# A change to a kernel

A Trainium2 kernel in raw Bass. Each change is traced through the code before it is run; then its result is given, and at the end why.

## The inputs

From the reference program:

~~~python
D_MODEL = 1024
BATCH = 1
SEQ = 256
DEPTH = 2
DEC_BATCH = 1
DEC_SEQ = 64
PAST_LEN = 512
CHUNK = 64
Q_BLOCK = 128
N_MIXERS = 2
N_DIFF_LAYERS = (DEPTH + 1) // 2
N_FOX_LAYERS = DEPTH // 2
DIFF_HEADS = 8
DIFF_HD = D_MODEL // (2 * DIFF_HEADS)
FOX_HEADS = 16
FOX_HD = D_MODEL // FOX_HEADS
N_GROUPS = 4
EXPERTS_PER_GROUP = 4
N_EXPERTS = N_GROUPS * EXPERTS_PER_GROUP
TOP_K_IN_GROUP = 2
D_EXPERT = 512
EPS = 1e-6
NEG_INF = -1e30
kernel_name = 'hybrid_diff_fox_hmoe_stream_step'
~~~

The reference program's inputs, by name, type and shape:

~~~text
x_prompt: float32 [1, 256, 1024]
x_sample: float32 [1, 64, 1024]
cache_diff_k: float32 [1, 1, 512, 8, 128]
cache_diff_v: float32 [1, 1, 512, 8, 128]
cache_fox_k: float32 [1, 1, 512, 16, 64]
cache_fox_v: float32 [1, 1, 512, 16, 64]
cache_fox_logf: float32 [1, 1, 512, 16]
norm_mix: float32 [2, 1024]
norm_ffn: float32 [2, 1024]
diff_w_in: float32 [1, 1024, 3072]
diff_w_out: float32 [1, 1024, 1024]
diff_q_norm: float32 [1, 64]
diff_k_norm: float32 [1, 64]
diff_lambda_q1: float32 [1, 64]
diff_lambda_k1: float32 [1, 64]
diff_lambda_q2: float32 [1, 64]
diff_lambda_k2: float32 [1, 64]
diff_subln: float32 [1, 128]
fox_w_in: float32 [1, 1024, 4112]
fox_b_f: float32 [1, 16]
fox_w_out: float32 [1, 1024, 1024]
fox_q_norm: float32 [1, 64]
fox_k_norm: float32 [1, 64]
moe_w_group: float32 [2, 1024, 4]
moe_b_group: float32 [2, 4]
moe_w_expert: float32 [2, 1024, 16]
moe_b_expert: float32 [2, 16]
moe_w_gate: float32 [2, 16, 1024, 512]
moe_w_up: float32 [2, 16, 1024, 512]
moe_w_down: float32 [2, 16, 512, 1024]
~~~

## The kernel

This version passes the check below. Parts that the changes do not touch are left out, as marked.

~~~python
from contextlib import ExitStack
import math
import numpy as np
import concourse.bass as bass
from concourse import mybir
F32 = mybir.dt.float32
F32R = mybir.dt.float32r
I32 = mybir.dt.int32
ALU = mybir.AluOpType
ACT = mybir.ActivationFunctionType
AX = mybir.AxisListType.X
P = 128
D = 1024
SEQ, DEC, PAST = 256, 64, 512
TILES = 3
TOK = TILES * P
KB = D // P
HD = 64
PAIRS = D // P
FOX_HEADS = 16
GROUPS, PER_GROUP, EXPERTS = 4, 4, 16
F = 512
EPS = 1e-6
SCALE = HD ** -0.5
CHUNK = 64
CAP = 128
LAMBDA_INIT = 0.8 - 0.6 * math.exp(0.0)
ROWS = [128, 128, 64]
# ... lines 29 to 34 left out
OUT_BLOCKS = D // F
BASE_IN, BASE_OUT, BASE_MOE = [0, 0], [0, 0], [0, 0]
_n = 0
for _l in range(2):
    BASE_IN[_l] = _n
    BASE_OUT[_l] = BASE_IN[_l] + 2 * IN_BLOCKS[_l]
# ... lines 41 to 49 left out
C_ID, C_IOTA, C_TRI, C_BEFORE, C_AFTER, C_ONE = (i * P for i in range(6))
# ... lines 51 to 76 left out
class Unit:
    def __init__(self, base, i, g=0):
        n = base + i
        self.slot, self.hslot, self.static = n % RAW, n % HI, n
        self.n = g * PER_LOOP + n
        self.arrivals = g * (16 * PER_LOOP // RAW) + 16 * (n // RAW + 1)
def build(nc, A):
    with ExitStack() as ctx:
        S = lambda name: ctx.enter_context(nc.semaphore(name))
# ... lines 86 to 102 left out
        before = cst[:, C_BEFORE:C_BEFORE + P]
        after = cst[:, C_AFTER:C_AFTER + P]
        ones = cst[:, C_ONE:C_ONE + P]
# ... lines 106 to 138 left out
        flag = sb("flag", [1, 8], I32)
        region = at[0]
        hT_hi = sb("hT_hi", [P, KB, TOK], F32R, offset=region)
        hT_lo = sb("hT_lo", [P, KB, TOK], F32R, offset=region + 12288)
        oT_hi = sb("oT_hi", [P, KB, TOK], F32R, offset=region)
        oT_lo = sb("oT_lo", [P, KB, TOK], F32R, offset=region + 12288)
# ... lines 145 to 157 left out
        low_out = sb("low_out", [DEC, 2, F], offset=at[0])
# ... lines 159 to 165 left out
        off_hi = sb("off_hi", [FOX_HEADS, 832], F32R, offset=gain_at)
# ... lines 167 to 185 left out
        h2 = sb("h2", [P, TILES, D])
        h2_hi = sb("h2_hi", [P, TILES, D], F32R)
# ... lines 188 to 207 left out
        total = rt(1)
        t16 = rt(48)
        ps = ctx.enter_context(nc.psum_tensor("ps", [P, 8, 512], F32))
# ... lines 211 to 220 left out
        def link(eng, which, ins):
            chain[which] += 1
            s = dve_chain if which == "dve" else pool_chain
            ins.then_inc(s, 1)
            eng.wait_ge(s, chain[which])
        per_layer = dict(
            sq0=3, rstd0=3, h_ready0=3, tr0=6, hi0=6, lo0=6, proj_done=12, low_moved=6, low_added=6, qk_sq=12, qk_ms=12, qk_r=4, qk_n1=12,
            qk_normed=12, qk_tr=12, qk_evac=12, v_copied=6, g_done=0, k_stored=16 * 2 * TILES, v_stored=16 * TILES,
            k_loaded0=64, k_loaded1=64, v_loaded0=64, v_loaded1=64,
# ... lines 230 to 236 stand in the diff
        BEFORE = [{name: l * n for name, n in per_layer.items()} for l in range(2)]
        OV = [{name: S(f"{name}{l}") for name in ("flag_ready", "over_load", "over_used", "over_act", "over_hid", "over_tr",
                                                  "over_ht", "over_done", "over_x")} for l in range(2)]
        fox = {name: S(f"fox_{name}") for name in ("wf_loaded", "lp_loaded", "wf_hi", "wf_lo", "f_done", "f_z", "f_exp",
                                                   "logf_ready", "logf_stored", "heads_ready", "off_done", "off_hi", "off_lo")}
# ... lines 242 to 273 left out
        def acc(b, t):
            return ps[:, 3 * (b % 2) + t, :]
# ... lines 276 to 283 left out
        def wait_sum(eng, B, name, base, b, t):
            if t < TILES - 1:
                eng.wait_ge(L[name], B[name] + 2 * b + t + 1)
            else:
                eng.wait_ge(units_used, Unit(base, 2 * b + 1).n + 1)
# ... lines 289 to 454 left out
        def _(act):
            A_ = nc.scalar.activation
            def split_hi(U):
                act.wait_ge(raw_ready[U.slot], U.arrivals)
                if U.static >= HI:
                    act.wait_ge(units_used, U.n - HI + 1)
                A_(w_hi[:, U.hslot, :], w_raw[:, U.slot, :], ACT.Copy).then_inc(hi_ready, 1)
# ... lines 462 to 464 left out
            for l in range(2):
                B = BEFORE[l]
                for t in range(TILES):
# ... lines 468 to 473 left out
                    A_(h[:, t, :], x[:, t, :], ACT.Square, accum_out=ss[:, t:t + 1]).then_inc(L["sq0"], 1)
                if l == 0:
                    split_slab(0, 0)
                for i in range(2 * TILES):
                    t, half = divmod(i, 2)
                    act.wait_ge(L["tr0"], B["tr0"] + i + 1)
                    dst, src = hi_part(hT_hi, i)
                    A_(dst, src, ACT.Copy).then_inc(L["hi0"], 1)
                split_slab(BASE_IN[l], 1)
                if l == 1:
                    act.wait_ge(fox["wf_loaded"], 16)
                    A_(w_f_hi[:, :, :], w_f[:, :, :], ACT.Copy).then_inc(fox["wf_hi"], 1)
                def evacuate_qk(b):
                    for t in range(TILES):
                        i = 3 * b + t
                        act.wait_ge(L["qk_tr"], B["qk_tr"] + i + 1)
                        bank = ps[:, 6 + i % 2, :].rearrange("p (k n) -> p k n", k=4)
                        pr = slice(4 * (b % 2), 4 * (b % 2) + 4)
                        if b < 2 and t < 2:
                            A_(qT[:, pr, t * P:(t + 1) * P], bank, ACT.Copy).then_inc(L["qk_evac"], 1)
                        elif b < 2:
                            act.wait_ge(L["q_zeroed"], B["q_zeroed"] + 1)
                            A_(q_diag[0:HD, pr, 0:DEC], bank[0:HD, :, 0:DEC], ACT.Copy)
                            A_(q_diag[HD:P, pr, DEC:P], bank[HD:P, :, 0:DEC], ACT.Copy).then_inc(L["qk_evac"], 1)
                        else:
                            n = ROWS[t]
                            A_(kT_new[:, pr, t * P:t * P + n], bank[:, :, 0:n], ACT.Copy).then_inc(L["qk_evac"], 1)
                for b in range(IN_BLOCKS[l]):
                    kind = in_kind(b)
                    split_hi(Unit(BASE_IN[l], 2 * b + 4))
                    for t in range(TILES):
                        wait_sum(act, B, "proj_done", BASE_IN[l], b, t)
                        n, src = ROWS[t], acc(b, t)
                        if t == 2:
                            if b == 0:
                                act.wait_ge(L["tr0"], B["tr0"] + 2 * TILES)
                            elif 2 <= b <= 5:
                                act.wait_ge(L["qk_n1"], B["qk_n1"] + 3 * (b - 2) + 3)
# ... lines 512 to 517 stand in the diff
                            if b >= 2:
                                act.wait_ge(L["qk_tr"], B["qk_tr"] + 3 * (b - 2) + t + 1)
                            A_(qk[0:n, b % 2, t, :], src[0:n, :], ACT.Square).then_inc(L["qk_sq"], 1)
                        elif kind == "v":
                            A_(v_new[0:n, t, (b - 4) * F:(b - 3) * F], src[0:n, :], ACT.Copy).then_inc(L["v_copied"], 1)
                        else:
                            if b == 6 and t == 0:
# ... lines 525 to 536 stand in the diff
                        A_(lf[:, 2, :], lf[:, 1, :], ACT.Exp, scale=-1.0).then_inc(fox["f_exp"], 1)
                    if l == 0 and b == 4:
                        act.wait_ge(lam_dots, 2)
                        A_(lamw[:, 2:4], lamw[:, 0:2], ACT.Exp).then_inc(lam_exps, 1)
                def alibi(p):
                    if p >= 2:
                        act.wait_ge(L["max_done"], B["max_done"] + 3 * (p - 2) + 3)
                    A_(bias[:, p % 2, :], dist[:, :], ACT.Copy, scale=2.0 ** -(p + 1)).then_inc(L["bias_ready"], 1)
                def square_head(j, p, t):
                    act.wait_ge(L["o_done"], B["o_done"] + j + 1)
                    if j >= 2:
                        act.wait_ge(L["o_sqd"], B["o_sqd"] + j - 1)
                    A_(o_sq[:, j % 2, :], o[:, t, p * P:(p + 1) * P], ACT.Square, accum_out=ms[0][:, j:j + 1]).then_inc(L["o_sqd"], 1)
                def past_keys(p):
                    act.wait_ge(L["past_tr"], B["past_tr"] + p + 1)
                    A_(kT_past[:, p % 2, :], ps[:, 5, :], ACT.Copy).then_inc(L["past_ev"], 1)
# ... lines 553 to 559 left out
                def copy_dT(j, p, t):
# ... lines 561 to 564 left out
                    if t < 2:
                        n = KEYS[t] * (1 if l == 0 else 2)
                        A_(dT[:, j % 2, 0:n], bank[:, 0:n], ACT.Copy).then_inc(L["dT_copied"], 1)
                    else:
                        A_(dT[:, j % 2, 0:4 * q], bank[:, 0:4 * q], ACT.Copy)
                        A_(dT[0:DEC, j % 2, 4 * q:5 * q], new_keys_T(j, l), ACT.Copy).then_inc(L["dT_copied"], 1)
# ... lines 571 to 593 left out
                for i in range(2 * TILES):
                    t, half = divmod(i, 2)
                    act.wait_ge(L["o_tr"], B["o_tr"] + i + 1)
                    dst, src = hi_part(oT_hi, i)
                    A_(dst, src, ACT.Copy).then_inc(L["o_hi"], 1)
                def move_out(b):
                    wait_sum(act, B, "out_done", BASE_OUT[l], b, 2)
                    A_(low_out[:, b, :], acc(b, 2)[DEC:P, :], ACT.Copy).then_inc(L["low_out_moved"], 1)
# ... lines 602 to 604 left out
                split_hi(Unit(BASE_OUT[l], 6))
                for t in range(TILES):
                    if t == 2:
                        move_out(1)
                    act.wait_ge(L["x_mid"], B["x_mid"] + TILES + t + 1)
                    if t == 0:
                        act.wait_ge(L["k_stored"], B["k_stored"] + 16 * 2 * TILES)
                        act.wait_ge(L["v_stored"], B["v_stored"] + 16 * TILES)
# ... lines 613 to 626 stand in the diff
                    wait_matrix(act, l, order, ("g", e), g)
                    if order is not FIRST:
                        act.wait_ge(L["hid_done"], B["hid_done"] + g * 4 + e)
                    A_(act_g[:, :], ps[:, 0, :], ACT.Silu).then_inc(L["silu_done"], 1)
                def hidden_hi(e, g):
                    act.wait_ge(L["hT_done"], B["hT_done"] + g * 4 + e + 1)
                    A_(hidT_hi[:, :, :].rearrange("p k n -> p (k n)"), ps[:, 2, :], ACT.Copy).then_inc(L["hT_hi"], 1)
                def gathered_hi(g):
                    for i in range(2):
                        act.wait_ge(L["gathered"], B["gathered"] + g * 2 + i + 1)
                        A_(xT_hi[:, 4 * i:4 * i + 4, :].rearrange("p k n -> p (k n)"), ps[:, 5 + i, :], ACT.Copy).then_inc(L["x_hi"], 1)
                def moe_round(order, g):
                    last = order is LAST
                    for m, (kind, e) in enumerate(order):
# ... lines 641 to 652 left out
                        if (kind, e) == ("d", 3):
                            wait_matrix(act, l, order, ("d", 3), g)
                            for i in range(2):
                                A_(y_hi[:, i * F:(i + 1) * F], ps[:, 3 + i, :], ACT.Copy).then_inc(L["y_hi"], 1)
# ... lines 657 to 661 left out
                act.wait_ge(L["logit_sb"], B["logit_sb"] + 2)
                A_(e2, dv, ACT.Exp).then_inc(L["gexp"], 1)
# ... lines 664 to 669 left out
                act.wait_ge(OV[l]["flag_ready"], 1)
                flag_v = act.value_load(flag[0:1, 0:1])
                with act.If(flag_v > 0):
                    with act.Fori(0, EXPERTS) as e:
                        for t in range(TILES):
                            act.wait_ge(OV[l]["over_used"], e * 18 + 6 * t + 3)
                            A_(act_g[:, :], ps[:, 0, :], ACT.Silu).then_inc(OV[l]["over_act"], 1)
                            act.wait_ge(OV[l]["over_tr"], e * TILES + t + 1)
                            A_(over_hT[:, :], ps[:, 2, :], ACT.Copy).then_inc(OV[l]["over_ht"], 1)
                            act.wait_ge(OV[l]["over_x"], e * TILES + t + 1)
        @block.tensor
        def _(pe):
            mm, tr = nc.tensor.matmul, nc.tensor.transpose
            def split_mm(out, a_hi, a_lo, b_hi, b_lo, start, stop):
                mm(out, a_hi, b_hi, start=start, stop=False)
                mm(out, a_hi, b_lo, start=False, stop=False)
                return mm(out, a_lo, b_hi, start=False, stop=stop)
            def unit_parts(U, n):
# ... lines 688 to 707 stand in the diff
                            free(b, t)
                        for k in range(4):
                            kb = 4 * half + k
                            ts = slice(t * P, (t + 1) * P)
                            if t < 2:
                                ins = split_mm(acc(b, t), a_hi[:, kb, ts], a_lo[:, kb, ts], hi[:, k, :], lo[:, k, :],
                                               start=(kb == 0), stop=(kb == KB - 1))
                            else:
                                mm(acc(b, t), a_hi[:, kb, ts], hi[:, k, :], start=(kb == 0), stop=False)
                                ins = mm(acc(b, t), a_hi[:, kb, ts], lo[:, k, :], start=False, stop=(kb == KB - 1))
                        if half == 1 and t < TILES - 1:
                            ins.then_inc(L[done], 1)
                    ins.then_inc(units_used, 1)
# ... lines 721 to 727 stand in the diff
                        for kb in range(KB):
                            ts = slice(t * P, (t + 1) * P)
                            out = ps[:, 7, t * 16:(t + 1) * 16]
                            mm(out, hT_hi[:, kb, ts], w_f_hi[:, kb, :], start=(kb == 0), stop=False)
                            if t < 2:
                                mm(out, hT_lo[:, kb, ts], w_f_hi[:, kb, :], start=False, stop=False)
                            else:
                                mm(out[0:DEC, :], hT_hi[:, kb, 2 * P + DEC:3 * P], w_f_hi[:, kb, :], start=False, stop=False)
                            ins = mm(out, hT_hi[:, kb, ts], w_f_lo[:, kb, :], start=False, stop=(kb == KB - 1))
                    ins.then_inc(fox["f_done"], 1)
                def key_offsets():
                    pe.wait_ge(fox["logf_ready"], 1)
                    pe.wait_ge(fox["lp_loaded"], 16)
# ... lines 741 to 750 left out
                    ins.then_inc(fox["off_done"], 1)
                def free_in(b, t):
# ... lines 753 to 759 left out
                def transpose_qk(b):
                    for t in range(TILES):
# ... lines 762 to 765 left out
                        elif l == 1:
                            pe.wait_ge(fox["off_lo"], 2)
                        n = ROWS[t]
                        for k in range(4):
# ... lines 770 to 776 stand in the diff
                        key_offsets()
                    if 1 <= b <= 4:
                        transpose_qk(b - 1)
# ... lines 780 to 841 left out
                def values(j, p, t):
                    pe.wait_ge(L["dT_copied"], B["dT_copied"] + j + 1)
                    if j >= 1:
                        pe.wait_ge(L["o_done"], B["o_done"] + j)
# ... lines 846 to 870 left out
                if l == 1:
                    pe.wait_ge(fox["heads_ready"], 1)
                scores(*its[0])
                scores(*its[1])
                for j, p, t in its:
# ... lines 876 to 878 left out
                        scores(*its[j + 2])
                    probs_T(j, p, t)
                    if j >= 1:
# ... lines 882 to 897 stand in the diff
                ins.then_inc(L["logits"], 1)
                pe.wait_ge(L["onehot"], B["onehot"] + 1)
                ohv = oh
# ... lines 901 to 910 stand in the diff
                    for i in range(2):
                        for k in range(4):
                            kb = 4 * i + k
                            for t in range(TILES):
                                for part, src in enumerate((h2_hi, h2_lo)):
                                    ins = mm(ps[:, 5 + i, k * P:(k + 1) * P], src[:, t, kb * P:(kb + 1) * P], pick[:, t, :],
# ... lines 917 to 924 left out
                def into(m, bank, g):
                    for half in range(2):
                        U = Unit(BASE_MOE[l], 2 * m + half, g)
# ... lines 928 to 934 left out
                def down(m, e, g):
                    pe.wait_ge(L["hT_lo"], B["hT_lo"] + g * 4 + e + 1)
                    for half in range(2):
                        U = Unit(BASE_MOE[l], 2 * m + half, g)
# ... lines 939 to 954 left out
                def back(g):
                    pe.wait_ge(L["y_lo"], B["y_lo"] + g * 2 + 2)
                    for i in range(2 * TILES):
# ... lines 958 to 962 left out
                        mm(ps[:, BACK[i], :], pickT[:, t, :], y_lo[:, cs], start=False, stop=True).then_inc(L["back_done"], 1)
                def moe_round(order, g):
                    last = order is LAST
                    for m, (kind, e) in enumerate(order):
# ... lines 967 to 978 left out
                            gather(g + 1)
                            slots(g + 1)
                        if (kind, e) == ("d", 2):
# ... lines 982 to 987 stand in the diff
                slots(0)
                into(1, 1, 0)
                with pe.Fori(0, GROUPS - 1) as g:
                    moe_round(ORDER, g)
                moe_round(LAST, GROUPS - 1)
                pe.wait_ge(OV[l]["flag_ready"], 1)
                flag_v = pe.value_load(flag[0:1, 0:1])
                with pe.If(flag_v > 0):
                    pe.sem_inc(OV[l]["over_used"], 1)
                    with pe.Fori(0, EXPERTS) as e:
                        for t in range(TILES):
# ... lines 999 to 1001 left out
                            for j in range(4):
                                pe.wait_ge(OV[l]["over_load"], e * 288 + 16 * (6 * t + j + 1))
# ... lines 1004 to 1007 left out
                                ins.then_inc(OV[l]["over_used"], 1)
                            pe.wait_ge(OV[l]["over_hid"], e * TILES + t + 1)
                            for k in range(4):
                                ins = tr(ps[:, 2, k * P:(k + 1) * P], hid[:, k * P:(k + 1) * P], ident)
                            ins.then_inc(OV[l]["over_tr"], 1)
                            pe.wait_ge(OV[l]["over_ht"], e * TILES + t + 1)
                            for j in range(2):
                                pe.wait_ge(OV[l]["over_load"], e * 288 + 16 * (6 * t + 4 + j + 1))
# ... lines 1016 to 1020 left out
                                ins.then_inc(OV[l]["over_used"], 1)
                            pe.wait_ge(OV[l]["over_x"], e * TILES + t + 1)
        @block.vector
        def _(dve):
            v = nc.vector
            def split_lo(U):
                dve.wait_ge(hi_ready, U.n + 1)
                v.tensor_tensor(w_lo[:, U.slot, :], w_raw[:, U.slot, :], w_hi[:, U.hslot, :].bitcast(F32), ALU.subtract).then_inc(lo_ready, 1)
            def split_slab(base, k, g=0):
                for half in range(2):
                    split_lo(Unit(base, 2 * k + half, g))
            def norm(B, rstd_name, which, l, dst, done):
                for t in range(TILES):
                    dve.wait_ge(L[rstd_name], B[rstd_name] + t + 1)
                    v.scalar_tensor_tensor(dst[:, t, :], x[:, t, :], rstd[:, t:t + 1], gain[:, which, :], ALU.mult, ALU.mult).then_inc(L[done], 1)
            v.memset(x[DEC:P, 2, :], 0.0).then_inc(x_padded, 1)
            for l in range(2):
                B = BEFORE[l]
                dve.wait_ge(gain_loaded[l][0], 16)
                norm(B, "rstd0", 0, l, h, "h_ready0")
                if l == 0:
                    split_slab(0, 0)
                for i in range(2 * TILES):
                    t, half = divmod(i, 2)
                    dve.wait_ge(L["hi0"], B["hi0"] + i + 1)
                    hi, src = hi_part(hT_hi, i)
                    v.tensor_tensor(lo_part(hT_hi, hT_lo, i), src, hi.bitcast(F32), ALU.subtract).then_inc(L["lo0"], 1)
                split_slab(BASE_IN[l], 1)
                if l == 1:
                    v.tensor_copy(pick_heads[:, :, :].rearrange("h p (c n) -> h (p c) n", c=2),
                                  ident[0:FOX_HEADS, 0:FOX_HEADS].unsqueeze(2).to_broadcast([FOX_HEADS, FOX_HEADS, DEC])).then_inc(fox["heads_ready"], 1)
                    dve.wait_ge(fox["wf_hi"], 1)
                    v.tensor_tensor(w_f_lo[:, :, :], w_f[:, :, :], w_f_hi[:, :, :].bitcast(F32), ALU.subtract).then_inc(fox["wf_lo"], 1)
                def forget_gates():
                    dve.wait_ge(fox["f_done"], 1)
# ... lines 1056 to 1060 left out
                    v.tensor_tensor(az, z, m0, ALU.max).then_inc(fox["f_z"], 1)
                    dve.wait_ge(fox["f_exp"], 1)
# ... lines 1063 to 1072 left out
                    v.scalar_tensor_tensor(logf[:, :, :].rearrange("p t h -> p (t h)"), q, -2.0, m0, ALU.mult, ALU.add).then_inc(fox["logf_ready"], 1)
                def offsets_lo():
                    dve.wait_ge(fox["off_hi"], 1)
                    v.scalar_tensor_tensor(off_lo[:, 0:320], ps[0:FOX_HEADS, 7, 0:320], -1.0 / SCALE, off_hi[:, 0:320].bitcast(F32),
                                           ALU.mult, ALU.subtract).then_inc(fox["off_lo"], 1)
                    dve.wait_ge(fox["off_hi"], 2)
                    v.scalar_tensor_tensor(off_lo[:, 320:832], ps[0:FOX_HEADS, 6, 0:512], 1.0 / SCALE, off_hi[:, 320:832].bitcast(F32),
                                           ALU.mult, ALU.subtract).then_inc(fox["off_lo"], 1)
                def add_low(b):
                    dve.wait_ge(L["low_moved"], B["low_moved"] + b + 1)
                    low = low_rows[:, b % 2, :]
                    v.tensor_tensor(low, low, acc(b, 2)[0:DEC, :], ALU.add).then_inc(L["low_added"], 1)
                for b in range(IN_BLOCKS[l]):
                    kind = in_kind(b)
                    split_lo(Unit(BASE_IN[l], 2 * b + 4))
                    if kind in "vg":
                        add_low(b)
                        split_lo(Unit(BASE_IN[l], 2 * b + 5))
                    if l == 0 and b == 0:
                        dve.wait_ge(qk_gains_loaded, 16 * 4)
                        dve.wait_ge(halves_ready, 2)
                    if kind in "qk":
                        for t in range(TILES):
                            n = ROWS[t]
                            if t == 2:
                                add_low(b)
                            dve.wait_ge(L["qk_sq"], B["qk_sq"] + 3 * b + t + 1)
                            v.tensor_reduce(ms[b % 2][0:n, 8 * t:8 * t + 8], qk[0:n, b % 2, t, :].rearrange("p (n d) -> p n d", d=HD), AX, ALU.add).then_inc(L["qk_ms"], 1)
                        if l == 1 and b == 1:
                            offsets_lo()
                        split_lo(Unit(BASE_IN[l], 2 * b + 5))
                        dve.wait_ge(L["qk_r"], B["qk_r"] + b + 1)
                        for t in range(TILES):
                            n = ROWS[t]
                            src = acc(b, t) if t < 2 else low_rows[:, b % 2, :]
                            v.tensor_tensor(qk[0:n, b % 2, t, :].rearrange("p (n d) -> p n d", d=HD), src[0:n, :].rearrange("p (n d) -> p n d", d=HD),
                                            rr[b % 2][0:n, 8 * t:8 * t + 8].unsqueeze(2).to_broadcast([n, 8, HD]), ALU.mult).then_inc(L["qk_n1"], 1)
                        for t in range(TILES):
                            dve.wait_ge(L["qk_n1"], B["qk_n1"] + 3 * b + t + 1)
                            n = ROWS[t]
# ... lines 1113 to 1117 left out
                    if l == 0 and b == 4:
                        dve.wait_ge(lam_loaded, 16 * 5)
                        for i in range(2):
                            v.tensor_tensor_reduce(lamv[:, 2 * i, :], lamv[:, 2 * i, :], lamv[:, 2 * i + 1, :], 1.0, 0.0,
                                                   ALU.mult, ALU.add, lamw[:, i:i + 1]).then_inc(lam_dots, 1)
# ... lines 1123 to 1132 left out
                def row_max(j, p, t):
# ... lines 1134 to 1144 left out
                    for c in range(members):
                        src = flat[:, 0:n] if t == 2 else ps[:, s + c, 0:n]
# ... lines 1147 to 1152 left out
                def mix(j, p, t):
# ... lines 1154 to 1164 left out
                    if t < 2:
                        w = KEYS[t]
                        link(dve, "dve", v.scalar_tensor_tensor(r[:, 1:2], r[:, 1:2], sums[:, 0:1], lamw[:, 5:6], ALU.mult, ALU.mult))
                        v.scalar_tensor_tensor(probs[:, j % 3, 0:w], probs[:, j % 3, w:2 * w], r[:, 1:2], probs[:, j % 3, 0:w],
                                               ALU.mult, ALU.add).then_inc(L["mixed"], 1)
# ... lines 1170 to 1172 left out
                def take_o(j, p, t):
# ... lines 1174 to 1176 left out
                    if l == 0 and t < 2:
                        v.tensor_scalar(o[:, t, cs], ps[:, 6, 0:P], rs[:, j % 3, 0:1], None, ALU.mult).then_inc(L["o_done"], 1)
                    elif l == 0:
                        v.tensor_copy(o[0:n, t, cs], ps[0:n, 6, 0:P]).then_inc(L["o_done"], 1)
                    else:
# ... lines 1182 to 1186 left out
                        ins.then_inc(L["o_done"], 1)
                def norm_head(j, p, t):
                    dve.wait_ge(L["o_r"], B["o_r"] + j + 1)
                    vw = o[:, t, p * P:(p + 1) * P]
                    v.scalar_tensor_tensor(vw, vw, rr[0][:, j:j + 1], subln[:, :], ALU.mult, ALU.mult).then_inc(L["o_normed"], 1)
# ... lines 1192 to 1208 left out
                        norm_head(*item)
                for i in range(2 * TILES):
                    t, half = divmod(i, 2)
                    dve.wait_ge(L["o_hi"], B["o_hi"] + i + 1)
                    hi, src = hi_part(oT_hi, i)
                    v.tensor_tensor(lo_part(oT_hi, oT_lo, i), src, hi.bitcast(F32), ALU.subtract).then_inc(L["o_lo"], 1)
                for b in range(OUT_BLOCKS):
                    if b == 1:
                        split_lo(Unit(BASE_OUT[l], 5))
                    split_lo(Unit(BASE_OUT[l], 4 + 2 * b))
                    for t in range(TILES):
                        wait_sum(dve, B, "out_done", BASE_OUT[l], b, t)
                        n = ROWS[t]
                        xs = x[0:n, t, b * F:(b + 1) * F]
                        ins = v.tensor_tensor(xs, xs, acc(b, t)[0:n, :], ALU.add)
                        if t == 2:
                            link(dve, "dve", ins)
                            dve.wait_ge(L["low_out_moved"], B["low_out_moved"] + b + 1)
                            ins = v.tensor_tensor(xs, xs, low_out[:, b, :], ALU.add)
                        ins.then_inc(L["x_mid"], 1)
                dve.wait_ge(gain_loaded[l][1], 16)
# ... lines 1230 to 1239 stand in the diff
                def first_of(dst, vals, top_):
                    K(v.tensor_tensor(t4, vals, b4(top_), ALU.is_equal))
                    K(v.tensor_tensor(t4, t4, prio3, ALU.mult))
                    K(v.tensor_reduce(dv, t4, AX, ALU.max))
                    K(v.tensor_tensor(dst, t4, b4(dv), ALU.is_equal))
                dve.wait_ge(L["logits"], B["logits"] + 1)
                K(v.tensor_tensor(lg, ps[:, 6, 0:60].rearrange("p (t n) -> p t n", t=3), b_router[:, l, :].unsqueeze(1).to_broadcast([P, 3, 20]), ALU.add))
                gl = lg[:, :, 0:4]
                K(v.tensor_reduce(gmx, gl, AX, ALU.max))
                v.tensor_tensor(gd, gl, b4(gmx), ALU.subtract).then_inc(L["logit_sb"], 1)
                first_of(oh, gl, gmx)
                v.tensor_tensor(oh, oh, b4(valid), ALU.mult).then_inc(L["onehot"], 1)
                dve.wait_ge(L["onehot"], B["onehot"] + 1)
                dve.wait_ge(L["ranks"], B["ranks"] + 1)
                K(v.tensor_tensor(t4, ps[:, 7, 0:12].rearrange("p (t g) -> p t g", t=3), oh, ALU.mult))
                K(v.tensor_tensor(t4b, t4, oh, ALU.add))
                K(v.tensor_scalar(pos, t4b, -1.0, None, ALU.add))
                def build_pick(g):
                    K_ = v.tensor_copy(pos_g[:, :], pos[:, :, bass.ds(g, 1)].rearrange("p t g -> p (t g)"))
                    K_.then_inc(L["pos_copied"], 1)
                    dve.wait_ge(L["pos_copied"], B["pos_copied"] + g + 1)
                    for t in range(TILES):
                        ins = v.tensor_scalar(pick[:, t, :], iota, pos_g[:, t:t + 1], None, ALU.is_equal)
# ... lines 1263 to 1270 stand in the diff
                                      oh[:, :, gi:gi + 1].to_broadcast([P, 3, 4]), ALU.mult))
                K(v.tensor_tensor(t16[:, 0:24], t16[:, 0:24], t16[:, 24:48], ALU.add))
                K(v.tensor_tensor(ig, t16[:, 0:12].rearrange("p (t e) -> p t e", t=3), t16[:, 12:24].rearrange("p (t e) -> p t e", t=3), ALU.add))
                K(v.tensor_reduce(v1, ig, AX, ALU.max))
                first_of(oh1, ig, v1)
                K(v.scalar_tensor_tensor(ig2, oh1, -1e30, ig, ALU.mult, ALU.add))
                K(v.tensor_reduce(v2, ig2, AX, ALU.max))
# ... lines 1278 to 1283 stand in the diff
                    dve.wait_ge(L["gexp"], B["gexp"] + 2)
                    K(v.tensor_scalar(w1, e2, 1.0, None, ALU.add))
                    K(v.reciprocal(w1, w1))
                    K(v.tensor_tensor(w1, w1, ptop, ALU.mult))
                    K(v.tensor_tensor(w2, w1, e2, ALU.mult))
                    K(v.tensor_tensor(t4, oh1, b4(w1), ALU.mult))
                    K(v.tensor_tensor(t4b, oh2, b4(w2), ALU.mult))
                    K(v.tensor_tensor(gate4, t4, t4b, ALU.add))
# ... lines 1292 to 1299 left out
                def hidden_lo(e, g):
                    dve.wait_ge(L["hT_hi"], B["hT_hi"] + g * 4 + e + 1)
                    v.tensor_tensor(hidT_lo[:, :, :].rearrange("p k n -> p (k n)"), ps[:, 2, :],
                                    hidT_hi[:, :, :].rearrange("p k n -> p (k n)").bitcast(F32), ALU.subtract).then_inc(L["hT_lo"], 1)
                def gathered_lo(g):
                    for i in range(2):
                        dve.wait_ge(L["x_hi"], B["x_hi"] + g * 2 + i + 1)
                        xs = slice(4 * i, 4 * i + 4)
                        v.tensor_tensor(xT_lo[:, xs, :].rearrange("p k n -> p (k n)"), ps[:, 5 + i, :],
                                        xT_hi[:, xs, :].rearrange("p k n -> p (k n)").bitcast(F32), ALU.subtract).then_inc(L["x_lo"], 1)
                def take_gates(g, first=False):
# ... lines 1311 to 1313 left out
                    v.tensor_reduce(slot_gate[:, :], ps[:, 7, 384:392].rearrange("p (a e) -> p e a", a=2), AX, ALU.add).then_inc(L["slot_gated"], 1)
                def add_back(g):
                    for i in range(2 * TILES):
                        t, c = divmod(i, 2)
                        dve.wait_ge(L["back_done"], B["back_done"] + g * 6 + i + 1)
                        xs = x[:, t, c * F:(c + 1) * F]
                        v.tensor_tensor(xs, xs, ps[:, BACK[i], :], ALU.add).then_inc(L["x_added"], 1)
                def take_pickT():
                    v.tensor_copy(pickT[:, :, :].rearrange("p t n -> p (t n)"), ps[:, 7, 0:384]).then_inc(L["pickT_taken"], 1)
                def moe_round(order, g):
                    last = order is LAST
                    for m, (kind, e) in enumerate(order):
# ... lines 1326 to 1349 left out
                        if ahead and not (last and m == len(order) - 1):
                            if late:
                                split_lo(Unit(BASE_MOE[l], 2 * (m + 4), g))
                            split_lo(Unit(BASE_MOE[l], 2 * (m + 4) + 1, g))
                    if last:
                        add_back(g)
                gathered_lo(0)
                gate_weights()
                take_gates(0, first=True)
                take_pickT()
                split_slab(BASE_MOE[l], 2)
                hidden(FIRST, 0, 0)
# ... lines 1362 to 1365 left out
                dve.wait_ge(OV[l]["flag_ready"], 1)
                flag_v = dve.value_load(flag[0:1, 0:1])
                kept = chain["dve"]
                with dve.If(flag_v > 0):
                    v.tensor_tensor(t4, gate4, b4(over), ALU.mult).then_inc(OV[l]["over_done"], 1)
                    dve.wait_ge(OV[l]["over_done"], 1)
                    for gi in range(GROUPS):
                        ins = v.tensor_tensor(over_gate[:, :, 4 * gi:4 * gi + 4], t4, oh[:, :, gi:gi + 1].to_broadcast([P, 3, 4]), ALU.mult)
                    ins.then_inc(OV[l]["over_done"], 1)
                    with dve.Fori(0, EXPERTS) as e:
                        dve.wait_ge(OV[l]["over_done"], e + 2)
                        v.tensor_copy(over_col[:, :], over_gate[:, :, bass.ds(e, 1)].rearrange("p t e -> p (t e)")).then_inc(OV[l]["over_done"], 1)
                        dve.wait_ge(OV[l]["over_done"], e + 3)
                        for t in range(TILES):
                            dve.wait_ge(OV[l]["over_used"], e * 18 + 6 * t + 5)
                            dve.wait_ge(OV[l]["over_act"], e * TILES + t + 1)
                            v.scalar_tensor_tensor(hid[:, :], act_g[:, :], over_col[:, t:t + 1], ps[:, 1, :], ALU.mult, ALU.mult).then_inc(OV[l]["over_hid"], 1)
                            dve.wait_ge(OV[l]["over_used"], e * 18 + 6 * t + 7)
                            for c in range(2):
                                xs = x[:, t, c * F:(c + 1) * F]
                                ins = v.tensor_tensor(xs, xs, ps[:, 3 + c, :], ALU.add)
                            ins.then_inc(OV[l]["over_x"], 1)
# ... lines 1388 to 1412 left out
~~~

## The check

Each version is built for the chip and then run in the instruction-level simulator with its race detector on. The run must end, and the outputs must be finite and agree with the reference within bounds. A version can fail by a data race, a semaphore race, a deadlock, NaN or inf, wrong values, a read of memory that it has not written, or a refusal by the build. The simulator fills memory that was never written with NaN and refuses most reads of bytes that still belong to an earlier tile. The race detector takes semaphore waits and drains, with what follows from them, as order. Queue order serves between TensorE's matmuls and transposes, except in the row-tile case below; on another engine it does not order a compute instruction's write after an earlier compute instruction's read, whatever the distance. It also counts as data races, when nothing orders them, two engines on one PSUM bank and 32-partition quadrant, reads included; two matmuls from different row tiles of one tiling mode into one bank and quadrant; and two Pool instructions in which different Q7 cores both read or both write the same 16 partitions, the cores being counted from each operand's start partition. A wait on an engine's compute instruction covers its earlier compute instructions. Most reads of SBUF or PSUM bytes last written under another tensor's name are refused, padding included.

## Change 1, to the kernel above

~~~diff
--- before.py
+++ after.py
@@ -230,7 +230,7 @@
             q_zeroed=1, bias_ready=8, alibi=16, past_tr=8, past_ev=8, scores_done=24, max_done=24, neg_done=24, exp_done=24,
             mixed=24, dT_done=24, dT_copied=24, pv_done=24, o_done=24, o_zeroed=1, o_sqd=24, o_r=24, o_normed=24, o_tr=6,
             o_hi=6, o_lo=6, out_done=4, low_out_moved=2, x_mid=6,
-            sq1=3, rstd1=3, h_ready1=3, tr1=6, ev1=6, h2hi=3, h2lo=3, logits=1, logit_sb=2, gexp=2, onehot=1, ranks=1,
+            sq1=3, rstd1=3, h_ready1=3, tr1=6, ev1=6, h2hi=3, h2lo=3, logits=1, logit_sb=2, gexp=2, onehot=1, ranks=2,
             routed=1, pos_copied=4, pickT_taken=4, pick_ready=4, gathered=8, slot_done=4, slot_gated=4, x_hi=8, x_lo=8, silu_done=16, hid_done=16,
             hT_done=16, hT_hi=16, hT_lo=16, y_hi=8, y_lo=8, back_done=24, x_added=24)
         L = {name: S(name) for name in per_layer}
@@ -512,6 +512,12 @@
                             elif b >= 6:
                                 act.wait_ge(L["v_copied"], B["v_copied"] + 3 * (b - 6) + 3)
                             A_(low_rows[:, b % 2, :], acc(b, t)[DEC:P, :], ACT.Copy).then_inc(L["low_moved"], 1)
+                            if l == 1 and b == 1:
+                                act.wait_ge(fox["off_done"], 1)
+                                A_(off_hi[:, 0:320], ps[0:FOX_HEADS, 7, 0:320], ACT.Copy, scale=-1.0 / SCALE).then_inc(fox["off_hi"], 1)
+                                A_(off_hi[:, 320:832], ps[0:FOX_HEADS, 6, 0:512], ACT.Copy, scale=1.0 / SCALE).then_inc(fox["off_hi"], 1)
+                            if 1 <= b <= 4:
+                                evacuate_qk(b - 1)
                             act.wait_ge(L["low_added"], B["low_added"] + b + 1)
                             src = low_rows[:, b % 2, :]
                         if kind in "qk":
@@ -525,12 +531,6 @@
                                 act.wait_ge(L["qk_tr"], B["qk_tr"] + 12)
                                 act.wait_ge(L["k_stored"], B["k_stored"] + 16 * 2 * TILES)
                             A_(gate[0:n, t, (b - 6) * F:(b - 5) * F], src[0:n, :], ACT.Sigmoid).then_inc(L["g_done"], 1)
-                    if l == 1 and b == 1:
-                        act.wait_ge(fox["off_done"], 1)
-                        A_(off_hi[:, 0:320], ps[0:FOX_HEADS, 7, 0:320], ACT.Copy, scale=-1.0 / SCALE).then_inc(fox["off_hi"], 1)
-                        A_(off_hi[:, 320:832], ps[0:FOX_HEADS, 6, 0:512], ACT.Copy, scale=1.0 / SCALE).then_inc(fox["off_hi"], 1)
-                    if 1 <= b <= 4:
-                        evacuate_qk(b - 1)
                     split_hi(Unit(BASE_IN[l], 2 * b + 5))
                     if l == 1 and b == 0:
                         act.wait_ge(fox["f_z"], 1)
@@ -613,14 +613,14 @@
                         if l == 1:
                             act.wait_ge(fox["logf_stored"], 16 * TILES)
                     A_(h2[:, t, :], x[:, t, :], ACT.Square, accum_out=ss[:, t:t + 1]).then_inc(L["sq1"], 1)
-                split_hi(Unit(BASE_OUT[l], 7))
                 for t in range(TILES):
-                    act.wait_ge(L["h_ready1"], B["h_ready1"] + t + 1)
-                    A_(h2_hi[:, t, :], h2[:, t, :], ACT.Copy).then_inc(L["h2hi"], 1)
                     for half in range(2):
                         i = 2 * t + half
                         act.wait_ge(L["tr1"], B["tr1"] + i + 1)
                         A_(h2T[:, 4 * half:4 * half + 4, t * P:(t + 1) * P], ps[:, i, :].rearrange("p (k n) -> p k n", k=4), ACT.Copy).then_inc(L["ev1"], 1)
+                for t in range(TILES):
+                    A_(h2_hi[:, t, :], h2[:, t, :], ACT.Copy).then_inc(L["h2hi"], 1)
+                split_hi(Unit(BASE_OUT[l], 7))
                 act.wait_ge(L["logit_sb"], B["logit_sb"] + 1)
                 A_(ge, gd, ACT.Exp).then_inc(L["gexp"], 1)
                 def silu(order, e, g):
@@ -688,20 +688,22 @@
                 hi = w_hi[:, U.hslot, :].rearrange("p (k n) -> p k n", n=n)
                 lo = w_lo[:, U.slot, :].rearrange("p (k n) -> p k n", n=n)
                 return hi, lo
-            def transposes(B, src, ready, done, counts=(1, 2, 3)):
-                for i in range(2 * TILES):
+            def transposes(B, src, ready, done, counts=(1, 2, 3), tiles=range(TILES)):
+                for i in range(2 * tiles[0], 2 * tiles[-1] + 2):
                     t, half = divmod(i, 2)
                     pe.wait_ge(L[ready], B[ready] + counts[t])
                     for k in range(4):
                         c = (4 * half + k) * P
                         ins = tr(ps[:, i, k * P:(k + 1) * P], src[:, t, c:c + P], ident)
                     ins.then_inc(L[done], 1)
-            def project(B, base, b, a_hi, a_lo, low, done, free):
+            def project(B, base, b, a_hi, a_lo, low, done, free, last_transposes):
                 for half in range(2):
                     U = Unit(base, 2 * b + half)
                     pe.wait_ge(lo_ready, U.n + 1)
                     hi, lo = unit_parts(U, F)
                     for t in range(TILES):
+                        if b == 0 and half == 0 and t == 2:
+                            last_transposes()
                         if b == 0:
                             pe.wait_ge(L[low], B[low] + 2 * t + half + 1)
                         if half == 0:
@@ -721,7 +723,9 @@
             pe.wait_ge(const_loaded, 16)
             for l in range(2):
                 B = BEFORE[l]
-                transposes(B, h, "h_ready0", "tr0")
+                transposes(B, h, "h_ready0", "tr0", tiles=(0, 1))
+                def last_in():
+                    transposes(B, h, "h_ready0", "tr0", tiles=(2,))
                 def forget_logits():
                     pe.wait_ge(fox["wf_lo"], 1)
                     for t in range(TILES):
@@ -770,7 +774,7 @@
                             ins = tr(ps[:, 6 + i % 2, k * P:k * P + n], qk[0:n, b % 2, t, k * P:(k + 1) * P], ident[0:n, 0:n])
                         ins.then_inc(L["qk_tr"], 1)
                 for b in range(IN_BLOCKS[l]):
-                    project(B, BASE_IN[l], b, hT_hi, hT_lo, "lo0", "proj_done", free_in)
+                    project(B, BASE_IN[l], b, hT_hi, hT_lo, "lo0", "proj_done", free_in, last_in)
                     if l == 1 and b == 0:
                         forget_logits()
                     if l == 1 and b == 1:
@@ -882,16 +886,21 @@
                         values(*its[j - 1])
                 values(*its[-1])
                 last_items = (3 * PAIRS - 2, 3 * PAIRS - 1, 3 * PAIRS)
-                transposes(B, o, "o_normed" if l == 0 else "o_done", "o_tr", counts=last_items)
+                o_ready = "o_normed" if l == 0 else "o_done"
+                transposes(B, o, o_ready, "o_tr", counts=last_items, tiles=(0, 1))
+                def last_out():
+                    transposes(B, o, o_ready, "o_tr", counts=last_items, tiles=(2,))
                 def free_out(b, t):
                     pass
                 for b in range(OUT_BLOCKS):
-                    project(B, BASE_OUT[l], b, oT_hi, oT_lo, "o_lo", "out_done", free_out)
-                transposes(B, h2, "h_ready1", "tr1")
-                pe.wait_ge(L["ev1"], B["ev1"] + 2 * TILES)
+                    project(B, BASE_OUT[l], b, oT_hi, oT_lo, "o_lo", "out_done", free_out, last_out)
+                transposes(B, h2, "h_ready1", "tr1", tiles=(0, 1))
                 if l == 0:
                     pe.wait_ge(small_loaded, 16 * SMALL)
                 for t in range(TILES):
+                    if t == 1:
+                        transposes(B, h2, "h_ready1", "tr1", tiles=(2,))
+                    pe.wait_ge(L["ev1"], B["ev1"] + 2 * t + 2)
                     for kb in range(KB):
                         ins = mm(ps[:, 6, t * 20:(t + 1) * 20], h2T[:, kb, t * P:(t + 1) * P], w_router[:, l, kb, :],
                                  start=(kb == 0), stop=(kb == KB - 1))
@@ -901,10 +910,9 @@
                 for t in range(TILES):
                     for s in range(t):
                         mm(ps[:, 7, 4 * t:4 * t + 4], ones, ohv[:, s, :], start=(s == 0), stop=False)
-                    mm(ps[:, 7, 4 * t:4 * t + 4], before, ohv[:, t, :], start=(t == 0), stop=True)
-                for s in range(TILES):
-                    ins = mm(ps[:, 7, 12:16], ones, ohv[:, s, :], start=(s == 0), stop=(s == TILES - 1))
-                ins.then_inc(L["ranks"], 1)
+                    ins = mm(ps[:, 7, 4 * t:4 * t + 4], before, ohv[:, t, :], start=(t == 0), stop=True)
+                    if t == TILES - 1:
+                        ins.then_inc(L["ranks"], 1)
                 pe.wait_ge(L["h2lo"], B["h2lo"] + TILES)
                 def gather(g):
                     pe.wait_ge(L["pick_ready"], B["pick_ready"] + g + 1)
@@ -982,6 +990,9 @@
                             hidden_T(3, g)
                     back(g)
                 gather(0)
+                for s in range(TILES):
+                    ins = mm(ps[:, 7, 12:16], ones, ohv[:, s, :], start=(s == 0), stop=(s == TILES - 1))
+                ins.then_inc(L["ranks"], 1)
                 pe.wait_ge(L["x_lo"], B["x_lo"] + 2)
                 into(0, 0, 0)
                 pe.wait_ge(L["routed"], B["routed"] + 1)
@@ -1230,10 +1241,10 @@
                 if l == 0:
                     dve.wait_ge(small_loaded, 16 * SMALL)
                 norm(B, "rstd1", 1, l, h2, "h_ready1")
-                split_lo(Unit(BASE_OUT[l], 7))
                 for t in range(TILES):
                     dve.wait_ge(L["h2hi"], B["h2hi"] + t + 1)
                     v.tensor_tensor(h2_lo[:, t, :], h2[:, t, :], h2_hi[:, t, :].bitcast(F32), ALU.subtract).then_inc(L["h2lo"], 1)
+                split_lo(Unit(BASE_OUT[l], 7))
                 K = lambda ins: link(dve, "dve", ins)
                 b4 = lambda ap: ap.unsqueeze(2).to_broadcast([P, 3, 4])
                 prio3 = prio.unsqueeze(1).to_broadcast([P, 3, 4])
@@ -1263,8 +1274,6 @@
                     ins.then_inc(L["pick_ready"], 1)
                 build_pick(0)
                 K(v.tensor_reduce(rank, t4, AX, ALU.add))
-                K(v.tensor_reduce(total, ps[:, 7, 12:16], AX, ALU.max))
-                v.tensor_scalar(flag[0:1, 0:1], total[0:1, :], float(CAP), None, ALU.is_gt).then_inc(OV[l]["flag_ready"], 1)
                 K(v.tensor_scalar(over, rank, float(CAP), None, ALU.is_ge))
                 for gi in range(GROUPS):
                     K(v.tensor_tensor(t16[:, 12 * gi:12 * gi + 12].rearrange("p (t e) -> p t e", t=3), lg[:, :, 4 + 4 * gi:8 + 4 * gi],
@@ -1278,6 +1287,9 @@
                 first_of(oh2, ig2, v2)
                 v.tensor_tensor(dv, v2, v1, ALU.subtract).then_inc(L["logit_sb"], 1)
                 def gate_weights():
+                    dve.wait_ge(L["ranks"], B["ranks"] + 2)
+                    K(v.tensor_reduce(total, ps[:, 7, 12:16], AX, ALU.max))
+                    v.tensor_scalar(flag[0:1, 0:1], total[0:1, :], float(CAP), None, ALU.is_gt).then_inc(OV[l]["flag_ready"], 1)
                     dve.wait_ge(L["gexp"], B["gexp"] + 1)
                     K(v.tensor_reduce(gsum, ge, AX, ALU.add))
                     K(v.reciprocal(ptop, gsum))
~~~

### Trace

1. The hunks, in order.
- H1: `ranks` per layer goes from 1 to 2.
- H2/H3: on ScalarE the `off_hi` copies (banks 7, 6) and `evacuate_qk(b - 1)` (banks 6, 7; `qk_tr`, `qk_evac`) move into t == 2, between the `low_moved` copy and the `low_added` wait.
- H4: ScalarE does six `h2T` copies (`tr1`, `ev1`, banks 0–5), then three `h2_hi` copies without the `h_ready1` wait, then `split_hi(Unit(BASE_OUT[l], 7))`.
- H5: `transposes` takes `tiles`; `project` calls `last_transposes()` at b 0, half 0, t 2 (banks 4, 5).
- H6/H7: `h` tile 2 is transposed through `last_in`.
- H8: likewise `o` through `last_out`; router matmuls (bank 6) wait on `ev1` per tile.
- H9/H10: the totals matmuls `ps[:, 7, 12:16]` move behind `gather(0)`, with a second `ranks` increment.
- H11: `split_lo(Unit(BASE_OUT[l], 7))` moves behind the `h2_lo` loop.
- H12/H13: `total` and `flag` move into `gate_weights` behind `ranks + 2`.

2. H1. TensorE increments `ranks` once after the rank matmuls and once after the totals: 2 per layer. VectorE waits for 1 and 2 in layer 0, 3 and 4 in layer 1. One engine increments, so each value names one instruction. The count agrees.

3. H2/H3, a cycle? `evacuate_qk(b - 1)` waits on `qk_tr` up to 3(b−1)+3. TensorE issues `transpose_qk(b - 1)` after `project(b)`, needing `qk_normed` of block b−1, which VectorE finished in its trip b−1. ScalarE reaches the new place only after `wait_sum` for (b, 2), so `project(b)` is over. For l 1, b 1: `transpose_qk(0)` waits `fox["off_lo"], 2`; `offsets_lo()` comes on VectorE after the reduce for t 2, which waits `qk_sq` ≥ 3·1+2+1 = 6. That Square for (b 1, t 2) now stands on ScalarE behind `evacuate_qk(0)`, which waits `qk_tr` ≥ B+1. Followed through:
- ScalarE: `off_hi` copies, then `act.wait_ge(L["qk_tr"], B["qk_tr"] + i + 1)` with i = 0, value 12+1 = 13.
- TensorE: `transpose_qk(0)`, with `elif l == 1: pe.wait_ge(fox["off_lo"], 2)` before its transposes. The `if` above it is left out. `key_offsets` leaves results in banks 7 and 6, which `offsets_lo` reads and which transposes i = 0 and 1 overwrite (`ps[:, 6 + i % 2, ...]`); the printed wait stands in that loop ahead of the transposes.
- VectorE, trip b 1: for t 2, `add_low(1)`, then `dve.wait_ge(L["qk_sq"], B["qk_sq"] + 3 * b + t + 1)`, value 12+6 = 18, then the reduce, and only after the loop `if l == 1 and b == 1: offsets_lo()`.
- ScalarE increments `qk_sq` to 18 with `A_(qk[0:n, b % 2, t, :], src[0:n, :], ACT.Square)` at b 1, t 2, after the `low_added` wait, which now follows `evacuate_qk(0)`.

4. Test of that cycle. Block b 1 is of kind q (`if b < 2` writes `qT`), so both the Square and the VectorE branch are taken. `evacuate_qk(0)` waits in turn for `qk_tr` 13, 14 and 15, so whichever of the trips i = 0, 1, 2 takes the `elif`, ScalarE cannot leave the function before `off_lo` reaches 2. The `off_lo` increments occur only in `offsets_lo`, called once at b 1, so a wait taken in `transpose_qk(0)` has no other source. Could the `elif` apply only to later trips? Transposes i = 0 and 1 are the first writers of banks 6 and 7 after `key_offsets`, and the VectorE read of those banks needs order against them; the only printed wait that gives it is this one. In the old order the Square for t 2 preceded both moved blocks, so `qk_sq` reached 18 first. Now: ScalarE waits `qk_tr`; TensorE waits `off_lo`; VectorE waits `qk_sq` 18; ScalarE owes it. The cycle closes in layer 1 on every schedule. In layer 0 the `elif` is skipped and no such edge exists.

5. H2 in layer 0, anything earlier? At b 1, `low_moved` rises before `evacuate_qk(0)`, so `add_low(1)` is free. ScalarE reads banks 6/7 while VectorE reads `acc(1, 2)`, bank 5: no shared bank. At b 4, `evacuate_qk(3)` needs `qk_normed` of block 3, which hangs on `split_lo` of unit 11 and `qk_r`; `split_hi` of unit 11 is in ScalarE trip 3, already issued. The `qk_r` producer is left out. No cycle shows.

6. H5–H7, banks. `acc(0, 0)`, `acc(0, 1)` are banks 0, 1, written after `lo0` ≥ 1 and 3 at half 0. Bank 1 held transpose i = 1; `lo0` ≥ 3 covers its readers, since `lo0` i follows `hi0` i. Tile 2 transposes write banks 4, 5, then `lo0` ≥ 5 is waited before bank 2. `hi0` 5 and 6 need `tr0` 5 and 6, now behind `lo_ready` for unit 0. In layer 0 `split_slab(0, 0)` precedes the hi/lo loops on both engines. In layer 1 the splits of the first units are left out. Earlier readers of banks 4, 5 are covered at least as well as before, the write being later.

7. H8, output side. `last_out` comes behind `lo_ready` for unit 0 of `BASE_OUT`. Router: t 0 waits `ev1` ≥ 2, t 1 ≥ 4, t 2 ≥ 6; tile 2 transposes are issued before the t 1 wait. Bank 6 is written while ScalarE reads banks 2–5: distinct. Each `start` clears bits of finished groups only; the Trainium skill, "PSUM — Partial Sum Buffer", states that data stays when bits are cleared.

8. H4/H11. The `h2_hi` copies follow the wait `tr1` ≥ 6, and that transpose waited `h_ready1` ≥ 3, so the read of `h2` is ordered through TensorE. `split_lo` of unit 7 waits `hi_ready`, raised after the `h2_hi` copies, which need nothing from later VectorE code. Closed.

9. H9/H10/H12/H13, bank 7. The totals write must follow the VectorE read of `ps[:, 7, 0:12]`. That read is chained by `K`, then `build_pick(0)` raises `pick_ready`, which `gather(0)` waits on: ordered. `slots(0)` writes bank 7 after `pe.wait_ge(L["routed"], ...)`; the `routed` increment is left out, within the tail of `gate_weights` region, so its order after the `total` read is not shown. `ranks + 2` needs only `gather(0)`, so `gate_weights` is not blocked. `flag` is written under its own name before `flag_ready`, as before. The layer 1 rewrite of `flag` is later than before.

10. Weighing. Layer 0 shows no fault in the printed lines; the open points are the left-out `qk_r` producer in step 5, the unseen splits in step 6 and the `routed` order in step 9, which would be possible faults only. The cycle of steps 3 and 4 is certain once layer 1 reaches b 1: `qk_tr` stays below 15, `off_lo` at 0, `qk_sq` at 17. The run is expected to stop there as a deadlock.

Verdict before the run: it deadlocks (chance of passing: 7 in 100).

### Result

The version deadlocked.

~~~text
DeadlockException: Deadlock detected!
simulate(): machine quiescent with 31 timeline(s) still parked — deadlock:
  core 0 I-1000: parked on SemWait { wait: SyncWait { sync_type: semaphore, id: 138, ant_name: Some("qk_ms"), wait_mode: sem_ge_imm, wait_value: Some(18), wait_reg: None }, receive_overhead_ns: 35 }
  core 0 I-1912: parked on SemWait { wait: SyncWait { sync_type: semaphore, id: 142, ant_name: Some("qk_tr"), wait_mode: sem_ge_imm, wait_value: Some(13), wait_reg: None }, receive_overhead_ns: 8 }
  core 0 I-476: parked on SemWait { wait: SyncWait { sync_type: semaphore, id: 108, ant_name: Some("units_used"), wait_mode: sem_ge_imm, wait_value: Some(117), wait_reg: None }, receive_overhead_ns: 0 }
  core 0 I-5017: parked on SemWait { wait: SyncWait { sync_type: semaphore, id: 236, ant_name: Some("fox_off_lo"), wait_mode: sem_ge_imm, wait_value: Some(2), wait_reg: None }, receive_overhead_ns: 29 }
[cut]
~~~

## Trying a fix

Steps 3 and 4 found this fault: the cut message shows ScalarE's `qk_tr` 13 and TensorE's `fox_off_lo` 2; `qk_ms` 18 likewise needs the t 2 reduce. `offsets_lo` must precede VectorE's `qk_sq` 18 wait; moving it keeps both early ScalarE blocks.

~~~diff
--- before.py
+++ after.py
@@ -1108,8 +1108,8 @@
                             if t == 2:
                                 add_low(b)
+                                if l == 1 and b == 1:
+                                    offsets_lo()
                             dve.wait_ge(L["qk_sq"], B["qk_sq"] + 3 * b + t + 1)
                             v.tensor_reduce(ms[b % 2][0:n, 8 * t:8 * t + 8], qk[0:n, b % 2, t, :].rearrange("p (n d) -> p n d", d=HD), AX, ALU.add).then_inc(L["qk_ms"], 1)
-                        if l == 1 and b == 1:
-                            offsets_lo()
                         split_lo(Unit(BASE_IN[l], 2 * b + 5))
                         dve.wait_ge(L["qk_r"], B["qk_r"] + b + 1)
~~~

After `add_low(1)`, VectorE needs only `off_hi` 1 and 2, which ScalarE raises before `evacuate_qk(0)`. `off_lo` then releases `transpose_qk(0)`, `qk_tr` releases ScalarE, and the Square brings `qk_sq` to 18. No count or space changes, and banks 6 and 7 keep their order. The remaining risk is a fault later in layer 1 or in the left-out `routed` and split lines; layer 0 took most of the same paths without stopping, so that weighs little. Chance of passing: 85 in 100.

The patched version passed the check.

The run confirms that the cycle is gone and that the open points in layer 1 hold in the simulator; the patched version was not run on a chip. The patch cures the fault: it drops no wait and keeps every part of the change, and only the t 2 reduce of layer 1, b 1 now stands behind `offsets_lo()`. "`offsets_lo` must precede" is too strong: moving `evacuate_qk(0)` back behind the Square there would also break the cycle, at the cost of that part of the change.

## Why change 1 failed

The rule comes from the code: an engine parked on a wait issues nothing behind it, so an increment that another engine needs before it can meet that wait has to stand ahead of the wait. Before the change the t = 2 `ACT.Square` preceded `evacuate_qk`, which protected these lines.

A chip would hang too (not run): the Trainium skill, "Debugging Trainium Hangs", names semaphore waits that cannot be met as a cause of hangs.

The trace in hindsight. Steps 3 and 4 decided it, and both hold. Step 4 rested on the left-out `if` above `elif l == 1`; the failing run shows that the first trip takes the `elif`. Steps 3 and 5 assumed the left-out `qk_normed` wait and `qk_r` producer; steps 6 and 9 rested on left-out splits and the `routed` increment. The failing run reached layer 1 with no report from those places in layer 0, and the patched version passed through them in both layers. The trace named no second fault, and none showed.

To carry over. When a block that waits on a semaphore moves earlier in an engine's stream, list the increments that now stand behind it and follow each through the other engines back to the moved wait. Do this for branches taken in one layer or one block only, such as `l == 1 and b == 1`.
